# A change to a kernel

A Trainium2 kernel in raw Bass for eight cores. Each change is traced through the code before it is run; then its result is given, and at the end why.

## The inputs

From the reference program:

~~~python
D_MODEL = 2048
BATCH = 1
SEQ = 256
DEPTH = 1
CHUNK = 64
N_META = 16
MIX_DIM = D_MODEL
MLA_HEADS = 8
D_NOPE = 128
D_ROPE = 64
D_QK = D_NOPE + D_ROPE
D_V = 128
Q_RANK = 384
KV_RANK = 512
ROPE_THETA = 10000.0
ATTN_DIM = MLA_HEADS * D_V
Q_BLOCK = 128
CONV_DIM = MIX_DIM - ATTN_DIM
CONV_WIDTH = 3
IN_DIM = Q_RANK + KV_RANK + D_ROPE + 3 * CONV_DIM
PEER_HEADS = 8
N_KEYS = 128
N_EXPERTS = N_KEYS * N_KEYS
D_KEY = 256
D_HALF = D_KEY // 2
PEER_TOPK = 16
PEER_BLOCK = 128
DEEPNORM_ALPHA = (2.0 * DEPTH) ** 0.25
DEEPNORM_BETA = (8.0 * DEPTH) ** -0.25
EPS = 1e-5
NEG_INF = -1e30
kernel_name = "hybrid_mla_shortconv_peer_deepnorm"
_drawn_inputs = setup_inputs
def setup_inputs(seed: int = 0) -> dict:
    key = jax.random.key(seed)
    ks = jax.random.split(key, 24)
    f32 = jnp.float32
    def nrm(k, shape, scale):
        return jax.random.normal(k, shape, f32) * scale
    def gain(k, shape):
        return 1.0 + 0.02 * jax.random.normal(k, shape, f32)
    return {
        "x": nrm(ks[0], (BATCH, SEQ, D_MODEL), 1.0),
        "meta_tokens": nrm(ks[1], (N_META, D_MODEL), 1.0),
        "ln0_g": gain(ks[2], (D_MODEL,)),
        "ln0_b": nrm(ks[3], (D_MODEL,), 0.02),
        "w_in": nrm(ks[4], (DEPTH, D_MODEL, IN_DIM), D_MODEL ** -0.5),
        "q_norm_g": gain(ks[5], (DEPTH, Q_RANK)),
        "kv_norm_g": gain(ks[6], (DEPTH, KV_RANK)),
        "w_uq": nrm(ks[7], (DEPTH, Q_RANK, MLA_HEADS * D_QK), Q_RANK ** -0.5),
        "w_ukv": nrm(ks[8], (DEPTH, KV_RANK, MLA_HEADS * (D_NOPE + D_V)), KV_RANK ** -0.5),
        "conv_w": nrm(ks[9], (DEPTH, CONV_WIDTH, CONV_DIM), CONV_WIDTH ** -0.5),
        "attn_out_g": gain(ks[10], (DEPTH, ATTN_DIM)),
        "conv_out_g": gain(ks[11], (DEPTH, CONV_DIM)),
        "w_o": nrm(ks[12], (DEPTH, MIX_DIM, D_MODEL), MIX_DIM ** -0.5 * DEEPNORM_BETA),
        "ln1_g": gain(ks[13], (DEPTH, D_MODEL)),
        "ln1_b": nrm(ks[14], (DEPTH, D_MODEL), 0.02),
        "peer_w_query": nrm(ks[15], (DEPTH, D_MODEL, PEER_HEADS * D_KEY), D_MODEL ** -0.5),
        "peer_sub_keys": nrm(ks[16], (DEPTH, 2, N_KEYS, D_HALF), D_HALF ** -0.5),
        "peer_u": nrm(ks[17], (DEPTH, N_EXPERTS, D_MODEL), D_MODEL ** -0.5),
        "peer_v": nrm(ks[18], (DEPTH, N_EXPERTS, D_MODEL), DEEPNORM_BETA),
        "ln2_g": gain(ks[19], (DEPTH, D_MODEL)),
        "ln2_b": nrm(ks[20], (DEPTH, D_MODEL), 0.02),
    }
def setup_inputs(seed=0):
    import zlib
    import numpy as np
    out = dict(_drawn_inputs(seed))
    spreads = {}
    factors = {}
    for name, (base, spread) in spreads.items():
        noise = np.random.default_rng([zlib.crc32(name.encode()), seed]).standard_normal(out[name].shape)
        drawn = base * np.exp(spread * noise) if base else spread * noise
        out[name] = __import__('jax').numpy.asarray(drawn.astype(out[name].dtype))
    for name, factor in factors.items():
        out[name] = (out[name] * factor).astype(out[name].dtype)
    return out
~~~

## The kernel

This version passes the check below. Parts that the changes do not touch are left out, as marked.

~~~python
from contextlib import ExitStack
import numpy as np
import concourse.bass as bass
from concourse import mybir
ALU = mybir.AluOpType
ACT = mybir.ActivationFunctionType
AX = mybir.AxisListType
F32 = mybir.dt.float32
U32 = mybir.dt.uint32
I32 = mybir.dt.int32
P = 128
CORES = 8
D = 2048
KT = D // P
SEQ, META = 256, 16
L = META + SEQ
T = SEQ // CORES
J = P // T
W = D // J
PREV = 2
HEADS, D_NOPE, D_ROPE, D_V = 8, 128, 64, 128
HALF = D_ROPE // 2
D_QK = D_NOPE + D_ROPE
Q_RANK, KV_RANK = 384, 512
QT, KVT = Q_RANK // P, KV_RANK // P
HPG = HEADS // J
CONV_DIM = 1024
CT = CONV_DIM // P
CONV_W = 3
CHUNK = 64
OFF_KR = Q_RANK + KV_RANK
OFF_B = OFF_KR + D_ROPE
OFF_C = OFF_B + CONV_DIM
OFF_H = OFF_C + CONV_DIM
PEER_HEADS, N_KEYS, D_HALF, TOPK = 8, 128, 128, 16
BATCHES = PEER_HEADS // J
TILES = BATCHES * TOPK
ALPHA = 2.0 ** 0.25
EPS = 1e-5
SCALE = float(D_QK) ** -0.5
NEG = -2.0 ** 100
THETA = 10000.0
KEY_TILES = [(0, P), (P, P), (2 * P, META)]
KV_W = KV_RANK + D_ROPE + Q_RANK
RING = 15
PAIRS = RING // 2
BN = 6
QUARTER_W = W // 4
MOST_W = W - QUARTER_W
WARM_MATMULS = 6
class Columns:
    def __init__(self, *fields):
        self.at, self.width = {}, 0
        for name, n in fields:
            self.at[name] = (self.width, n)
            self.width += n
    def cut(self, array, name, parts=P):
        lo, n = self.at[name]
        return array[0:parts, lo:lo + n]
EARLY = Columns(("ident", P), ("same_token", P), ("block_mask", J), ("ln0_gT", KT), ("ln0_bT", KT),
                ("conv_w", CT * CONV_W), ("conv_g", CT))
ROWS = Columns(("ln0_g", W), ("ln0_b", W), ("kv_g", KV_RANK), ("q_g", Q_RANK), ("attn_g", HPG * D_V), ("mask", L),
               ("ln1_g", W), ("ln1_b", W), ("ln2_g", W), ("ln2_b", W))
MIDDLE = Columns(("key_cos", 3 * HALF), ("key_sin", 3 * HALF), ("q_cos", HALF), ("q_sin", HALF),
                 ("iota", TOPK), ("sub_keys", 2 * N_KEYS))
SPREADS = [(lo, min(512, ROWS.width - lo)) for lo in range(0, ROWS.width, 512)]
ROW_PARTS = J * len(SPREADS)
def order_of_tokens(core):
    own = META + core * T
    first = list(range(own - PREV, own + T))
    return first + [p for p in list(range(META, L)) + list(range(META)) if p not in first]
def constants(core):
    pos = np.array(order_of_tokens(core))
    p = np.arange(P)
    inv = (1.0 / (np.float32(THETA) ** (np.arange(0, D_ROPE, 2, dtype=np.float32) / D_ROPE))).astype(np.float32)
    def tables(positions):
        ang = positions.astype(np.float32)[:, None] * inv[None, :]
        return np.cos(ang), np.sin(ang)
    key_cos, key_sin = np.zeros((2, P, 3, HALF), np.float32)
    for t, (lo, n) in enumerate(KEY_TILES):
        key_cos[:n, t], key_sin[:n, t] = tables(pos[lo:lo + n])
    q_cos, q_sin = tables(META + core * T + p % T)
    chunk = np.where(pos < META, 0, (pos - META) // CHUNK + 1)
    mask = np.where(chunk <= core * T // CHUNK + 1, 0.0, NEG)
    return {
        "ident": np.eye(P), "same_token": p[:, None] % T == p[None, :] % T,
        "block_mask": p[:, None] // T == np.arange(J)[None, :],
        "mask": np.broadcast_to(mask, (J, L)), "key_cos": key_cos.reshape(P, -1), "key_sin": key_sin.reshape(P, -1),
        "q_cos": q_cos, "q_sin": q_sin, "iota": np.broadcast_to(np.arange(TOPK), (P, TOPK)),
    }
X_ORDER = (2, 0, 1)
STREAM = ([("x", t) for t in X_ORDER]
          + [item for i in range(KT // 2) for item in (("ch", 2 * i), ("ch", 2 * i + 1), ("kvq", i))]
          + [("uq", k) for k in range(QT)] + [("b", k) for k in range(KT // 2)] + [("uk", k) for k in range(2)]
          + [("uv", k) for k in range(2)] + [("wo", k) for k in range(KT)] + [("pq", k) for k in range(KT)])
N_LOADS = len(STREAM)
LATE = (TILES - 2, TILES - 1)
KEPT, FIRST_OWNER, LAST_OWNER, PERIOD = 12, 8, 27, 3
ENTRIES = tuple(range(FIRST_OWNER, TILES))
OWNERS = tuple(g for g in ENTRIES if g < KEPT or g <= LAST_OWNER and (g - KEPT) % PERIOD < PERIOD - 1)
N_ENTRIES, N_OWNERS = len(ENTRIES), len(OWNERS)
KEPT_OWNERS = KEPT - FIRST_OWNER
FIRST_BATCH = TOPK - FIRST_OWNER
OWNER_SETS = (slice(0, KEPT_OWNERS), slice(KEPT_OWNERS, N_OWNERS, 2), slice(KEPT_OWNERS + 1, N_OWNERS, 2))
N_GROUPS = -(-N_ENTRIES // 4)
UNSKIPPED_DOTS = 6
ID0 = 8192.0
PLACE = {item: n for n, item in enumerate(STREAM)}
def build(nc, x_all, early_in, rows_in, middle_in, weights, peer_uv, out):
    ctx = ExitStack()
    def sb(name, shape, dt=F32):
        return ctx.enter_context(nc.sbuf_tensor(name, shape, dt))
    def sem(name):
        return ctx.enter_context(nc.semaphore(name))
    with ctx:
        ring = sb("ring", [P, RING, D])
        early, middle = sb("early", [P, EARLY.width]), sb("middle", [P, MIDDLE.width])
        rows_sb = sb("rows_sb", [P, ROWS.width])
        hT = sb("hT", [P, KT * L])
        own_h = sb("own_h", [P, W])
        stats, own_stats = sb("stats", [P, 3, J * BN]), sb("own_stats", [P, 2 * BN])
        spread_stats = sb("spread_stats", [P, J * 2 * BN])
        mv = sb("mv", [P, 4, 2])
        std, rstd = sb("std", [P, 4]), sb("rstd", [P, 1])
        ln0_scale = sb("ln0_scale", [P, 3, 2])
        ones, eps = sb("ones", [P, P]), sb("eps", [P, 1])
        y, tap = sb("y", [P, CT, T]), sb("tap", [P, CT, T])
        square = sb("square", [P, KV_RANK])
        mean_sq = sb("mean_sq", [P, 8])
        rms = sb("rms", [P, 8])
        ckv = sb("ckv", [P, 3, KV_RANK])
        krot, rope_a = sb("krot", [P, 3, D_ROPE]), sb("rope_a", [P, D_ROPE])
        cqn, cqT = sb("cqn", [T, Q_RANK]), sb("cqT", [P, QT, T])
        ckvT, krT = sb("ckvT", [P, KVT * L]), sb("krT", [D_ROPE, L])
        qn, qrot, qrope_a = sb("qn", [P, HPG, D_NOPE]), sb("qrot", [P, HPG, D_ROPE]), sb("qrope_a", [P, HPG, D_ROPE])
        qnT, qrT = sb("qnT", [P, HPG, P]), sb("qrT", [D_ROPE, HPG, P])
        qp, qpT = sb("qp", [P, HPG * KV_RANK]), sb("qpT", [P, KVT * HPG * P])
        prob = sb("prob", [P, HPG * L])
        smx = sb("smx", [P, HPG, 4])
        pT, pTm = sb("pT", [P, 2 * HPG * P]), sb("pTm", [META, HPG * P])
        on, mixA = sb("on", [P, HPG, D_V]), sb("mixA", [P, HPG, P])
        bsb, oc, mixC = sb("bsb", [P, CONV_DIM // J]), sb("oc", [P, CT, T]), sb("mixC", [P, CT, T])
        conv_rms = sb("conv_rms", [P, T])
        tv, ti = sb("tv", [P, 2, TOPK]), sb("ti", [P, 2, TOPK], U32)
        tif = sb("tif", [P, 2, TOPK])
        best, bi = sb("best", [P, TOPK]), sb("bi", [P, TOPK], U32)
        bhl, bhlf = sb("bhl", [P, 2, TOPK], U32), sb("bhlf", [P, 2, TOPK])
        key = sb("key", [P, 2, TILES])
        row_f, rows, late_rows = sb("row_f", [P, TILES]), sb("rows", [P, TILES], U32), sb("late_rows", [P, 6], U32)
        gate, gsum = sb("gate", [P, TILES]), sb("gsum", [P, 4])
        dot, acted = sb("dot", [P, TILES, 2]), sb("acted", [P, TILES, 2])
        count_i, count = sb("count_i", [P, N_KEYS + TILES], I32), sb("count", [P, N_KEYS + TILES])
        id_sum, gate_sum, partner = sb("id_sum", [P, TILES]), sb("gate_sum", [P, TILES]), sb("partner", [P, TILES])
        lower, higher, paired = sb("lower", [P, TILES]), sb("higher", [P, TILES]), sb("paired", [P, TILES])
        skipped, keep, owned = sb("skipped", [P, TILES]), sb("keep", [P, TILES]), sb("owned", [P, TILES])
        partner_i, partner_token = sb("partner_i", [P, TILES], U32), sb("partner_token", [P, TILES])
        def reuse(buffer, *shapes):
            lo = 0
            for shape in shapes:
                n, names = int(np.prod(shape)), "abc"[:len(shape)]
                yield buffer[:, lo:lo + n].rearrange(f"p ({' '.join(names)}) -> p {' '.join(names)}",
                                                     **dict(zip(names, shape)))
                lo += n
            assert lo <= buffer.shape[1]
        resid, h1, h1_alpha, spread, mixing, sc, sc2, pqT, cand = reuse(
            hT, (W,), (W,), (W,), (J, P), (TILES, T), (2, N_KEYS), (2, N_KEYS), (2, P), (TOPK * TOPK,))
        hot, cand2, pq = reuse(ckvT, (2, TOPK, TOPK), (TOPK * TOPK,), (2 * D_HALF,))
        h1T, gate_rows = reuse(qpT, (J, P), (N_OWNERS, T))
        key_distance, = reuse(own_h, (4, N_KEYS))
        key2_places = ([prob[:, n * 2 * N_KEYS:(n + 1) * 2 * N_KEYS] for n in range(2)]
                       + [square[:, n * 2 * N_KEYS:(n + 1) * 2 * N_KEYS] for n in range(2)])
        table = tap[:, :, :].rearrange("p c t -> p (c t)")
        h1_rows = rows_sb[:, 0:D]
        key1T_places = ([ckv[:, t, :] for t in range(3)] + [qp[:, n * 512:(n + 1) * 512] for n in range(2)]
                        + [rows_sb[:, D:D + 512]])
        iota, mine = count[:, 0:N_KEYS], count[:, N_KEYS:N_KEYS + TILES]
        row_chunks, row_blocks = square[0:ROW_PARTS, :], ckv[0:ROW_PARTS, :, :].rearrange("p t n -> p (t n)")
        csb, = reuse(pT, (W,))
        usb, = reuse(prob, (W,))
        meta_part, q_part = reuse(qp, (KV_RANK,), (Q_RANK + D_ROPE,))
        avT, = reuse(qp, (KVT, HPG * P))
        qp, = reuse(qp, (HPG, KV_RANK))
        pT, = reuse(pT, (2, HPG * P))
        key1T_places += [pT[:, 0, :]]
        prob, = reuse(prob, (HPG, L))
        hT = hT[:, :].rearrange("p (k n) -> p k n", k=KT)
        ckvT = ckvT[:, :].rearrange("p (m n) -> p m n", m=KVT)
        qpT = qpT[:, :].rearrange("p (m n) -> p m n", m=KVT)
        psum = ctx.enter_context(nc.psum_tensor("psum", [P, 8 * 512], F32))
        ps = [psum[:, b * 512:(b + 1) * 512] for b in range(8)]
        partner_h1 = psum[:, 4 * 512:8 * 512]
        out_rows = psum[:, QUARTER_W:QUARTER_W + W]
        out_most, out_rest = out_rows[:, 0:MOST_W], out_rows[:, MOST_W:W]
        ident, same_token = EARLY.cut(early, "ident"), EARLY.cut(early, "same_token")
        landed = [sem(f"landed{s}") for s in range(RING)]
        gathered = [sem(f"gathered{s}") for s in range(PAIRS)]
        late_u_landed = [sem(f"late_u{g}_landed") for g in LATE]
        next_to_last_v_landed, last_v_landed = sem("next_to_last_v_landed"), [sem(f"last_v{h}_landed") for h in range(3)]
        early_loaded, rows_loaded, middle_loaded = sem("early_loaded"), sem("rows_loaded"), sem("middle_loaded")
        blocks_made, rows_spread, rows_copied = sem("blocks_made"), sem("rows_spread"), sem("rows_copied")
        used = {kind: sem(f"{kind}_used") for kind in ("ch", "kvq", "uq", "b", "uk", "uv", "wo", "pq", "u", "v")}
        vec_step = sem("vec_step")
        eps_set, var_ready, rooted = sem("eps_set"), sem("var_ready"), sem("rooted")
        ln0_scaled, x_normed_act, x_normed_dve = sem("ln0_scaled"), sem("x_normed_act"), sem("x_normed_dve")
        own_picked, own_ready = sem("own_picked"), sem("own_ready")
        stats_spread, stats_folded = sem("stats_spread"), sem("stats_folded")
        h_turned, hT_even, hT_odd = sem("h_turned"), sem("hT_even"), sem("hT_odd")
        c_copied, u_ready, u_turned, conv_done = sem("c_copied"), sem("u_ready"), sem("u_turned"), sem("conv_done")
        kv_done, q_parted, meta_parted = sem("kv_done"), sem("q_parted"), sem("meta_parted")
        folded, squared = sem("folded"), sem("squared")
        cq_ready, cq_turned, cqT_ready = sem("cq_ready"), sem("cq_turned"), sem("cqT_ready")
        ckv_ready, krot_ready, k_turned = sem("ckv_ready"), sem("krot_ready"), sem("k_turned")
        kT_act, kT_dve = sem("kT_act"), sem("kT_dve")
        qn_ready, qr_ready, q_turned, qnT_ready, qrT_ready = (sem("qn_ready"), sem("qr_ready"), sem("q_turned"),
                                                              sem("qnT_ready"), sem("qrT_ready"))
        qp_act, qp_dve, qp_turned = sem("qp_act"), sem("qp_dve"), sem("qp_turned")
        qpT_act, qpT_dve = sem("qpT_act"), sem("qpT_dve")
        scored, shifted, exped, p_ready = sem("scored"), sem("shifted"), sem("exped"), sem("p_ready")
        p_turned, pT_copied, pTm_copied = sem("p_turned"), sem("pT_copied"), sem("pTm_copied")
        av_done, av_act, av_dve = sem("av_done"), sem("av_act"), sem("av_dve")
        o_squared, o_summed, o_normed, o_turned, mixA_ready = (sem("o_squared"), sem("o_summed"), sem("o_normed"),
                                                               sem("o_turned"), sem("mixA_ready"))
        b_copied, b_turned, oc_squared, oc_summed, mixC_ready = (sem("b_copied"), sem("b_turned"), sem("oc_squared"),
                                                                 sem("oc_summed"), sem("mixC_ready"))
        spread_ready = sem("spread_ready")
        h1_ready, h1_turned, h1T_act, h1T_dve, h1_spread = (sem("h1_ready"), sem("h1_turned"), sem("h1T_act"),
                                                            sem("h1T_dve"), sem("h1_spread"))
        pq_copied, pq_turned, pqT_copied, keyed, sc_copied = (sem("pq_copied"), sem("pq_turned"), sem("pqT_copied"),
                                                              sem("keyed"), sem("sc_copied"))
        best_shifted, gate_exped, rows_ready, gated = (sem("best_shifted"), sem("gate_exped"), sem("rows_ready"),
                                                       sem("gated"))
        gelu_done, mixing_ready = sem("gelu_done"), sem("mixing_ready")
        most_done = sem("most_done")
        counted, count_ready, h1_copied = sem("counted"), sem("count_ready"), sem("h1_copied")
        keys_ready, key_distant, key2_made = sem("keys_ready"), sem("key_distant"), sem("key2_made")
        key1_made = {batch: sem(f"key1_made{batch}") for batch in range(BATCHES)}
        tabled, key1_turned, key1T_copied = sem("tabled"), sem("key1_turned"), sem("key1T_copied")
        table_copied, looked_up, lookup_read = sem("table_copied"), sem("looked_up"), sem("lookup_read")
        token_rows_ready, token_rows_turned = sem("token_rows_ready"), sem("token_rows_turned")
        token_rowsT_copied, mixing_joined = sem("token_rowsT_copied"), sem("mixing_joined")
        partner_h1_ready = sem("partner_h1_ready")
        out_ready, stored = sem("out_ready"), sem("stored")
        def pair(g):
            lo = 2 * (g % PAIRS)
            return ring[:, lo:lo + 2, :].rearrange("p s n -> p (s n)")
        def slot(kind, k, width=D):
            if kind in ("u", "v"):
                return pair(k)[:, 0:D] if kind == "u" else pair(k)[:, D:2 * D]
            return ring[:, PLACE[kind, k] % RING, 0:width]
        spare_slot = ring[:, RING - 1, :]
        token_rows = spare_slot[:, 0:N_OWNERS * P].rearrange("p (i n) -> p i n", i=N_OWNERS)
        def key1(n):
            at = (n - FIRST_BATCH) % TOPK
            return spare_slot[:, at * N_KEYS:(at + 1) * N_KEYS]
        def key1T(n):
            return key1T_places[n // 4][:, (n % 4) * P:(n % 4 + 1) * P]
        def token_rowsT(i):
            return key1T_places[i // 4][:, (i % 4) * P:(i % 4 + 1) * P]
        def wait_landed(eng, kind, k):
            n = PLACE[kind, k]
            eng.wait_ge(landed[n % RING], 16 * (n // RING + 1))
        def wait_gathered(eng, g):
            eng.wait_ge(gathered[g % PAIRS], 16 * (g // PAIRS + 1))
        def wait_slot_free(eng, n):
            if n >= RING:
                kind, k = STREAM[n - RING]
                if kind == "x":
                    eng.wait_ge(hT_odd, KT // 2)
                else:
                    eng.wait_ge(used[kind], k + 1)
        def wait_pair_free(eng, g):
            if g >= PAIRS:
                eng.wait_ge(used["v"], g - PAIRS + 1)
            else:
                latest = max(n for n in range(N_LOADS) if n % RING in (2 * g, 2 * g + 1))
                kind, k = STREAM[latest]
                eng.wait_ge(used[kind], k + 1)
        spread_banks = (0, 1, 2, 4, 5, 6, 7, 0, 1)
        assert len(spread_banks) == len(SPREADS)
        def ch_part(k, which, g):
            return slot("ch", k).rearrange("p (w g n) -> p w g n", w=2, g=2)[:, which, g]
        def kvq_part(k, lo, n):
            return slot("kvq", k // 2, 2 * KV_W).rearrange("p (k n) -> p k n", k=2)[:, k % 2, lo:lo + n]
# ... lines 284 to 301 left out
        def _(pool):
# ... lines 303 to 306 left out
            def number(tiles, first):
                lo, step, n = N_KEYS + tiles[0], tiles[1] - tiles[0], len(tiles)
                nc.gpsimd.iota(count_i[:, lo:lo + step * (n - 1) + 1:step], [[P, n]], base=int(ID0) + P * first,
                               channel_multiplier=1).then_inc(counted, 1)
            nc.gpsimd.iota(count_i[:, :], [[1, N_KEYS + TILES]], base=0, channel_multiplier=0).then_inc(counted, 1)
            pool.wait_ge(counted, 1)
            number(OWNERS[0:KEPT_OWNERS], 0)
            number(OWNERS[KEPT_OWNERS::2], KEPT_OWNERS)
            number(OWNERS[KEPT_OWNERS + 1::2], KEPT_OWNERS + len(OWNERS[KEPT_OWNERS::2]))
            between = tuple(range(KEPT + 2, LAST_OWNER + 2, PERIOD))
            beyond = tuple(g for g in range(LAST_OWNER + 1, TILES) if g not in between)
            number(between, N_OWNERS)
            number(beyond, N_OWNERS + len(between))
            pool.wait_ge(counted, 6)
            nc.gpsimd.tensor_copy(count[:, :], count_i[:, :]).then_inc(count_ready, 1)
            def gather(o, pieces, index, done):
                source = peer_uv.rearrange("e (h n) -> (e h) n", h=pieces) if pieces > 1 else peer_uv[:, :]
                pool.indirect_dma_start(o, None, source, bass.IndirectOffsetOnAxis(ap=index, axis=0),
                                        bounds_check=pieces * N_KEYS * N_KEYS - 1, oob_is_err=False).then_inc(done, 16)
            for g in range(LATE[0]):
                if g == 0:
                    pool.wait_ge(rows_ready, 1)
                elif g == KEPT:
                    pool.wait_ge(rows_ready, 2)
                wait_pair_free(pool, g)
# ... lines 332 to 341 left out
        def _(pe):
            mm = nc.tensor.matmul
            def rows_of(j, n=T):
                return slice(j * n, (j + 1) * n)
            def fold_stats(bank, count, width):
                pe.wait_ge(stats_spread, count)
                mm(ps[bank][:, 0:width], same_token, spread_stats[:, 0:width], start=True, stop=True
                   ).then_inc(stats_folded, 1)
            def spread_rows(n):
                lo, w = SPREADS[n]
                if spread_banks[n] in spread_banks[:n]:
                    pe.wait_ge(rows_copied, spread_banks.index(spread_banks[n]) + 1)
                mm(ps[spread_banks[n]][:, 0:w], row_blocks[:, n * P:(n + 1) * P], row_chunks[:, 0:w],
                   start=True, stop=True).then_inc(rows_spread, 1)
# ... lines 356 to 374 left out
            def conv_inputs(k):
                pe.wait_ge(hT_even if k % 2 == 0 else hT_odd, k // 2 + 1)
                wait_landed(pe, "ch", k)
                for which in range(2):
                    for g in range(2):
                        last = mm(ps[which][rows_of(g, 64), :], hT[:, k, 0:64], ch_part(k, which, g),
                                  start=k == 0, stop=k == KT - 1)
                last.then_inc(used["ch"], 1)
            def latent(k):
                wait_landed(pe, "kvq", k // 2)
                for t in range(2):
                    mm(ps[4 + t][:, :], hT[:, k, t * P:(t + 1) * P], kvq_part(k, 0, KV_RANK),
                       start=k == 0, stop=k == KT - 1)
                    last = mm(ps[2][:, t * D_ROPE:(t + 1) * D_ROPE], hT[:, k, t * P:(t + 1) * P],
                              kvq_part(k, KV_RANK, D_ROPE), start=k == 0 and t == 0, stop=k == KT - 1 and t == 1)
                if k == KT - 1:
                    last.then_inc(kv_done, 1)
            def latent_quarters(i):
                first, final = i == 0, i == KT // J - 1
                for what, bank, at, lo, n, tokens in (
                        ("ckv", 6, 0, 0, KV_RANK, slice(L - T, L)),
                        ("q", 7, 0, KV_RANK + D_ROPE, Q_RANK, slice(PREV, PREV + T)),
                        ("kr", 7, Q_RANK, KV_RANK, D_ROPE, slice(L - T, L))):
                    for j in range(J):
                        k = J * i + j
                        last = mm(ps[bank][rows_of(j), at:at + n], hT[:, k, tokens], kvq_part(k, lo, n),
                                  start=first and what != "kr", stop=final and what != "q")
                        if what == "kr" and j % 2 == 1:
                            last.then_inc(used["kvq"], 1)
# ... lines 404 to 414 left out
            def gate_b(i):
                wait_landed(pe, "b", i)
                if i == 0:
                    pe.wait_ge(c_copied, 1)
                w = slot("b", i).rearrange("p (k j n) -> p k j n", k=2, j=J)
                for kk in range(2):
                    k = 2 * i + kk
                    for j in range(J):
                        last = mm(ps[0][rows_of(j), 0:CONV_DIM // J], hT[:, k, PREV:PREV + T], w[:, kk, j],
                                  start=k == 0, stop=k == KT - 1)
                last.then_inc(used["b"], 1)
# ... lines 426 to 514 left out
            pe.wait_ge(pT_copied, 1)
            pe.wait_ge(pTm_copied, 1)
            for m in range(KVT):
                o = ps[6 + m // 2][:, (m % 2) * HPG * P:(m % 2 + 1) * HPG * P]
                for t, (lo, n) in enumerate(KEY_TILES):
                    last = mm(o, ckv[0:n, t, m * P:(m + 1) * P], pT[:, t, :] if t < 2 else pTm[:, :],
                              start=t == 0, stop=t == 2)
                if m % 2 == 1:
                    last.then_inc(av_done, 1)
            def project(n):
                wait_landed(pe, "wo", n)
                for j in range(J):
                    if n < CT:
                        stat = mixC[:, n, :]
                    else:
                        h = n - CT
                        stat = mixA[:, h % HPG, (h // HPG) * T:(h // HPG + 1) * T]
                    last = mm(ps[1][rows_of(j), :], stat, slot("wo", n)[:, j * W:(j + 1) * W],
                              start=False, stop=n == KT - 1)
                last.then_inc(used["wo"], 1)
            pe.wait_ge(av_act, 1)
            pe.wait_ge(av_dve, 1)
            for i in range(HPG):
                for m in range(KVT):
                    if i == 0 and m % 2 == 0:
                        wait_landed(pe, "uv", m // 2)
                    w = slot("uv", m // 2).rearrange("p (m h n) -> p m h n", m=2, h=HEADS)[:, m % 2]
                    for j in range(J):
                        last = mm(ps[2][rows_of(j), i * D_V:(i + 1) * D_V],
                                  avT[:, m, i * P + j * T:i * P + (j + 1) * T], w[:, HPG * j + i],
                                  start=m == 0, stop=m == KVT - 1)
                    if i == HPG - 1 and m % 2 == 1:
                        last.then_inc(used["uv"], 1)
            mm(ps[1][:, :], ident, own_h[:, :], start=True, stop=False)
            pe.wait_ge(mixC_ready, 1)
            project(0)
            project(1)
            pe.wait_ge(o_squared, 1)
            mm(ps[3][:, 0:1], same_token, mean_sq[:, 4:5], start=True, stop=True).then_inc(o_summed, 1)
            project(2)
            project(3)
            pe.wait_ge(o_normed, 1)
            for i in range(HPG):
                last = nc.tensor.transpose(ps[3][:, P + i * P:P + (i + 1) * P], on[:, i, :], ident)
            last.then_inc(o_turned, 1)
            for n in range(4, CT):
                project(n)
            pe.wait_ge(mixA_ready, 1)
            for n in range(CT, KT):
                project(n)
            fold_stats(3, 1, J * BN)
            pe.wait_ge(h1_ready, 1)
            for m in range(J):
                last = nc.tensor.transpose(ps[2 + m // 2][:, (m % 2) * P:(m % 2 + 1) * P], h1[:, m * P:(m + 1) * P],
                                           ident)
            last.then_inc(h1_turned, 1)
            def query(n):
                wait_landed(pe, "pq", n)
                batch, i = n // (KT // 2), n % (KT // 2)
                w = slot("pq", n).rearrange("p (k j n) -> p k j n", k=2, j=J)
                for kk in range(2):
                    k = 2 * i + kk
                    for j in range(J):
                        last = mm(ps[batch][rows_of(j), 0:2 * D_HALF], h1T[:, k % J, (k // J) * T:(k // J + 1) * T],
                                  w[:, kk, j], start=k == 0, stop=k == KT - 1)
                last.then_inc(used["pq"], 1)
            def turn_query(batch):
                pe.wait_ge(pq_copied, batch + 1)
                if batch:
                    pe.wait_ge(sc_copied, batch)
                for c in range(2):
                    last = nc.tensor.transpose(ps[3][:, c * P:(c + 1) * P], pq[:, c * D_HALF:(c + 1) * D_HALF], ident)
                last.then_inc(pq_turned, 1)
            def score_keys(batch):
                pe.wait_ge(pqT_copied, batch + 1)
                sub = MIDDLE.cut(middle, "sub_keys")
                for c in range(2):
                    last = mm(ps[3][:, (2 + c) * P:(3 + c) * P], pqT[:, c, :], sub[:, c * N_KEYS:(c + 1) * N_KEYS],
                              start=True, stop=True)
                last.then_inc(keyed, 1)
            pe.wait_ge(h1T_act, 1)
            pe.wait_ge(h1T_dve, 1)
            for n in range(KT // 2):
                query(n)
            turn_query(0)
            query(KT // 2)
            score_keys(0)
            pe.wait_ge(spread_ready, 1)
            for j in range(J):
                last = mm(ps[4 + j][:, :], spread[:, j, :], h1, start=True, stop=True)
            last.then_inc(h1_spread, 1)
            def add_to_table(n):
                batch = ENTRIES[n] // TOPK
                pe.wait_ge(key1_made[batch], n + 1 - batch * FIRST_BATCH)
                pe.wait_ge(key2_made, 2 * (n + 1))
                mm(ps[2][:, 0:2 * N_KEYS], key1(n), key2_places[n % 4], start=n == 0, stop=n == N_ENTRIES - 1
                   ).then_inc(tabled, 1)
                group = n // 4
                if n % 4 == 0 and group >= 4:
                    pe.wait_ge(key1T_copied, group - 3)
                nc.tensor.transpose(ps[4 + group % 4][:, (n % 4) * P:(n % 4 + 1) * P], key1(n), ident
                                    ).then_inc(key1_turned, 1)
            def look_up(n):
                pe.wait_ge(key1T_copied, n // 4 + 1)
                if n >= 2:
                    pe.wait_ge(lookup_read, n - 1)
                width = 2 * N_KEYS if ENTRIES[n] in OWNERS else N_KEYS
                mm(ps[2 + n % 2][:, 0:width], key1T(n), table[:, 0:width], start=True, stop=True
                   ).then_inc(looked_up, 1)
            for n in range(KT // 2 + 1, KT - 1):
                query(n)
            pe.wait_ge(h1_copied, J)
            for n in range(FIRST_BATCH // 2):
                add_to_table(n)
            query(KT - 1)
            turn_query(1)
            score_keys(1)
            for n in range(FIRST_BATCH // 2, N_ENTRIES):
                add_to_table(n)
            mm(out_most, ident, h1_alpha[:, 0:MOST_W], start=True, stop=False)
            mm(out_rest, ident, h1_alpha[:, MOST_W:W], start=True, stop=False)
            def v_part(g, j, lo, n):
                return slot("v", g).rearrange("p (q j n) -> p j q n", q=4, j=J)[:, j, lo:lo + n]
            def turn_token_rows():
                pe.wait_ge(token_rows_ready, len(OWNER_SETS))
                for i in range(N_OWNERS):
                    group = i // 4
                    if i % 4 == 0 and group >= 2:
                        pe.wait_ge(token_rowsT_copied, group - 1)
                    nc.tensor.transpose(ps[2 + group % 2][:, (i % 4) * P:(i % 4 + 1) * P], token_rows[:, i, :], ident
                                        ).then_inc(token_rows_turned, 1)
            def spread_partner_h1(i):
                if i:
                    pe.wait_ge(used["u"], OWNERS[i - 1] + 1)
                else:
                    pe.wait_ge(token_rowsT_copied, -(-N_OWNERS // 4))
                for j in range(J):
                    last = mm(ps[4 + j][:, :], token_rowsT(i)[rows_of(j), :], h1_rows[rows_of(j), j * 512:(j + 1) * 512],
                              start=True, stop=True)
                last.then_inc(partner_h1_ready, 1)
            for g in range(TILES - 1):
                if g == UNSKIPPED_DOTS - 1:
                    pe.wait_ge(table_copied, 1)
                    pe.wait_ge(sc_copied, 2)
                    look_up(0)
                    look_up(1)
                elif g == UNSKIPPED_DOTS:
                    for n in range(2, N_ENTRIES):
                        look_up(n)
                    turn_token_rows()
                elif g == OWNERS[0] - 1:
                    spread_partner_h1(0)
                if g in OWNERS:
                    i = OWNERS.index(g)
                    if i + 1 < N_OWNERS:
                        spread_partner_h1(i + 1)
                    pe.wait_ge(mixing_joined, i + 1)
                else:
                    pe.wait_ge(mixing_ready, g + 1)
                if g in LATE:
                    pe.wait_ge(next_to_last_v_landed, 16)
                else:
                    wait_gathered(pe, g)
                for j in range(J):
                    mm(out_most[rows_of(j), :], mixing[:, g, :], v_part(g, j, 0, 3), start=False, stop=False)
                for j in range(J):
                    last = mm(out_rest[rows_of(j), :], mixing[:, g, :], v_part(g, j, 3, 1), start=False, stop=False)
                last.then_inc(used["v"], 1)
                if g == LATE[0] - 1:
                    for n in range(WARM_MATMULS):
                        mm(ps[2][:, 0:W // 2], ident, h1_alpha[:, 0:W // 2], start=True, stop=True)
            g = TILES - 1
            pe.wait_ge(mixing_ready, g + 1)
            pe.wait_ge(last_v_landed[0], 16)
            for j in range(J):
                mm(out_most[rows_of(j), 0:W // 2], mixing[:, g, :], v_part(g, j, 0, 2), start=False, stop=False)
            pe.wait_ge(last_v_landed[1], 16)
            for j in range(J):
                last = mm(out_most[rows_of(j), W // 2:], mixing[:, g, :], v_part(g, j, 2, 1), start=False, stop=True)
            last.then_inc(most_done, 1)
            pe.wait_ge(last_v_landed[2], 16)
            for j in range(J):
                last = mm(out_rest[rows_of(j), :], mixing[:, g, :], v_part(g, j, 3, 1), start=False, stop=True)
            last.then_inc(used["v"], 1)
            fold_stats(3, 2, J * 2 * BN)
        @block.scalar
        def _(act):
            act.dma_start(early[:, :], early_in[:, :]).then_inc(early_loaded, 16)
            act.dma_start(row_chunks[:, :], rows_in[:, :]).then_inc(rows_loaded, 16)
            def copy_rows(n):
                lo, w = SPREADS[n]
                act.wait_ge(rows_spread, n + 1)
                nc.scalar.copy(rows_sb[:, lo:lo + w], ps[spread_banks[n]][:, 0:w]).then_inc(rows_copied, 1)
            def root(o, mean_square, scale=1.0):
                nc.scalar.activation(o, mean_square, ACT.Sqrt, scale=scale, bias=eps[0:o.shape[0], :]
                                     ).then_inc(rooted, 1)
            def deviation(norm, col, parts=P):
                act.wait_ge(var_ready, norm)
                root(std[0:parts, col:col + 1], mv[0:parts, col, 1:2])
            act.wait_ge(eps_set, 1)
            for n, (t, copies) in enumerate(zip(X_ORDER, (range(0, 5), range(5, 7), range(7, 9)))):
                deviation(n + 1, t, KEY_TILES[t][1])
                if t == 0:
                    act.wait_ge(ln0_scaled, 1)
                    nc.scalar.activation(slot("x", 0), slot("x", 0), ACT.Identity, scale=ln0_scale[:, 0, 0:1],
                                         bias=ln0_scale[:, 0, 1:2]).then_inc(x_normed_act, 1)
                for c in copies:
                    copy_rows(c)
            act.wait_ge(early_loaded, 16)
            g0, b0 = EARLY.cut(early, "ln0_gT"), EARLY.cut(early, "ln0_bT")
            for k in range(0, KT, 2):
                act.wait_ge(h_turned, k + 1)
                nc.scalar.activation(hT[:, k, :], ps[4 + k % 4][:, 0:L], ACT.Identity, scale=g0[:, k:k + 1],
                                     bias=b0[:, k:k + 1]).then_inc(hT_even, 1)
            def mean_square(src, dim, col, done, parts=P):
                nc.scalar.activation(square[0:parts, 0:src.shape[-1]], src, ACT.Square, scale=float(dim) ** -0.5,
                                     accum_out=mean_sq[0:parts, col:col + 1]).then_inc(done, 1)
            act.wait_ge(used["kvq"], KT // 2)
            nc.scalar.copy(q_part, ps[7][:, 0:Q_RANK + D_ROPE]).then_inc(q_parted, 1)
            nc.scalar.copy(csb, ps[0][:, :]).then_inc(c_copied, 1)
            act.wait_ge(folded, 1)
            for n, (src, dim, col, parts) in enumerate((
                    (ps[7][0:T, 0:Q_RANK], Q_RANK, 3, T), (ps[4], KV_RANK, 0, P), (ps[5], KV_RANK, 1, P),
                    (ps[6][0:META, :], KV_RANK, 2, META))):
                if col == 2:
                    act.wait_ge(folded, 3)
                mean_square(src, dim, col, squared, parts)
                act.wait_ge(squared, n + 1)
                root(rms[0:parts, col:col + 1], mean_sq[0:parts, col:col + 1])
            act.wait_ge(cq_turned, 1)
            nc.scalar.copy(cqT[:, :, :], ps[7][:, 0:QT * T].rearrange("p (k n) -> p k n", k=QT)).then_inc(cqT_ready, 1)
            act.wait_ge(used["uq"], QT)
            nc.scalar.copy(qn[:, :, :], ps[7][:, 0:HPG * D_QK].rearrange("p (i n) -> p i n", i=HPG)[:, :, 0:D_NOPE]
                           ).then_inc(qn_ready, 1)
            for m in (0, 2):
                act.wait_ge(k_turned, m + 1)
                nc.scalar.copy(ckvT[:, m, :], ps[2 + m][:, 0:L]).then_inc(kT_act, 1)
            act.wait_ge(q_turned, 1)
            nc.scalar.copy(qnT[:, :, :], ps[6][:, 0:HPG * P].rearrange("p (i n) -> p i n", i=HPG)
                           ).then_inc(qnT_ready, 1)
            act.wait_ge(used["b"], KT // 2)
            nc.scalar.copy(bsb[:, :], ps[0][:, 0:CONV_DIM // J]).then_inc(b_copied, 1)
            act.wait_ge(used["uk"], 2)
            nc.scalar.copy(qp[:, 0, :], ps[6][:, :]).then_inc(qp_act, 1)
            act.wait_ge(qp_turned, 1)
            nc.scalar.copy(qpT[:, :, 0:P], ps[6][:, :].rearrange("p (m n) -> p m n", m=KVT)).then_inc(qpT_act, 1)
            for i in range(HPG):
                act.wait_ge(shifted, i + 1)
                nc.scalar.activation(prob[:, i, :], prob[:, i, :], ACT.Exp, bias=smx[:, i, 1:2], scale=SCALE,
                                     accum_out=smx[:, i, 2:3]).then_inc(exped, 1)
            act.wait_ge(p_turned, 1)
            nc.scalar.copy(pT[:, :, :], ps[4][:, :].rearrange("p (t n) -> p t n", t=2)).then_inc(pT_copied, 1)
            act.wait_ge(oc_summed, 1)
            root(conv_rms[:, :], ps[0][:, 2 * P:2 * P + T], 1.0 / CONV_DIM)
            act.wait_ge(av_done, 1)
            nc.scalar.copy(avT[:, 0:2, :], ps[6][:, :].rearrange("p (m n) -> p m n", m=2)).then_inc(av_act, 1)
            act.wait_ge(used["uv"], 2)
            mean_square(ps[2][:, 0:HPG * D_V], HEADS * D_V, 4, o_squared)
            act.wait_ge(o_summed, 1)
            root(rms[:, 4:5], ps[3][:, 0:1])
            deviation(4, 3)
            act.wait_ge(h1_turned, 1)
            nc.scalar.copy(h1T[:, 0:2, :], ps[2][:, 0:2 * P].rearrange("p (m n) -> p m n", m=2)).then_inc(h1T_act, 1)
            def queries(batch):
                act.wait_ge(used["pq"], (batch + 1) * KT // 2)
                if batch:
                    act.wait_ge(pq_turned, batch)
                nc.scalar.copy(pq[:, :], ps[batch][:, 0:2 * D_HALF]).then_inc(pq_copied, 1)
                act.wait_ge(pq_turned, batch + 1)
                if batch:
                    act.wait_ge(keyed, batch)
                nc.scalar.copy(pqT, ps[3][:, 0:2 * P].rearrange("p (c n) -> p c n", c=2)
                               ).then_inc(pqT_copied, 1)
            def softmax_gate(batch):
                act.wait_ge(best_shifted, batch + 1)
                nc.scalar.activation(gate[:, batch * TOPK:(batch + 1) * TOPK], best[:, :], ACT.Exp, bias=gsum[:, 0:1], scale=1.0,
                                     accum_out=gsum[:, 1:2]).then_inc(gate_exped, 1)
            queries(0)
            act.wait_ge(h1_spread, 1)
            for j in range(J):
                nc.scalar.copy(h1_rows[:, j * 512:(j + 1) * 512], ps[4 + j][:, :]).then_inc(h1_copied, 1)
            softmax_gate(0)
            queries(1)
            softmax_gate(1)
            def copy_key1T(group):
                n = min(4, N_ENTRIES - 4 * group)
                act.wait_ge(key1_turned, 4 * group + n)
                nc.scalar.copy(key1T_places[group][:, 0:n * P], ps[4 + group % 4][:, 0:n * P]).then_inc(key1T_copied, 1)
            for group in range(FIRST_BATCH // 4):
                copy_key1T(group)
            act.wait_ge(keys_ready, 2)
            act.wait_ge(count_ready, 1)
            for n in range(FIRST_BATCH, N_ENTRIES):
                g, i = ENTRIES[n], n - FIRST_BATCH
                if n >= TOPK:
                    act.wait_ge(key1_turned, n - TOPK + 1)
                nc.scalar.activation(key_distance[:, i % 2, :], iota, ACT.Abs, scale=-1.0, bias=key[:, 0, g:g + 1]
                                     ).then_inc(key_distant, 1)
                act.wait_ge(key_distant, i + 1)
                nc.scalar.activation(key1(n), key_distance[:, i % 2, :], ACT.Relu, scale=-1.0, bias=ones[:, 0:1]
                                     ).then_inc(key1_made[1], 1)
# ... lines 816 to 819 left out
            for g in range(TILES):
# ... lines 821 to 826 left out
                act.wait_ge(used["u"], g + 1)
                n = 2 if g in OWNERS else 1
                nc.scalar.activation(acted[:, g, 0:n], dot[:, g, 0:n], ACT.Gelu).then_inc(gelu_done, 1)
                act.wait_ge(gelu_done, g + 1)
# ... lines 831 to 838 left out
        def _(dve):
            steps = [0]
            def step(ins):
                steps[0] += 1
                ins.then_inc(vec_step, 1)
            def settle():
                dve.wait_ge(vec_step, steps[0])
            def link(ins):
                step(ins)
                settle()
            roots = [0]
            def rooted_next():
                roots[0] += 1
                dve.wait_ge(rooted, roots[0])
            def spread_own(width):
                mask = EARLY.cut(early, "block_mask")
                shape = [P, J, width]
                nc.vector.tensor_tensor(spread_stats[:, 0:J * width].rearrange("p (j s) -> p j s", j=J),
                                        own_stats[:, 0:width].unsqueeze(1).to_broadcast(shape),
                                        mask.unsqueeze(2).to_broadcast(shape), ALU.mult).then_inc(stats_spread, 1)
            def block_norm(o, src, g, b, bank, count, done, width, pieces=1):
                dve.wait_ge(stats_folded, count)
                nc.vector.bn_aggr(mv[:, 3, :], ps[bank][:, 0:J * width]).then_inc(var_ready, 1)
                dve.wait_ge(var_ready, 3 + count)
                cuts = [slice(n * W // pieces, (n + 1) * W // pieces) for n in range(pieces)]
                step(nc.vector.scalar_tensor_tensor(out=resid, in0=src, scalar=mv[:, 3, 0:1], in1=g,
                                                    op0=ALU.subtract, op1=ALU.mult))
                rooted_next()
                link(nc.vector.reciprocal(rstd[:, :], std[:, 3:4]))
                for cut in cuts:
                    nc.vector.scalar_tensor_tensor(out=o[:, cut], in0=resid[:, cut], scalar=rstd[:, 0:1], in1=b[:, cut],
                                                   op0=ALU.mult, op1=ALU.add).then_inc(done, 1)
            def row_stats(t):
                n = KEY_TILES[t][1]
                wait_landed(dve, "x", t)
                for c in range(J):
                    step(nc.vector.bn_stats(stats[0:n, t, c * BN:(c + 1) * BN],
                                            slot("x", t)[0:n, c * 512:(c + 1) * 512]))
                settle()
                nc.vector.bn_aggr(mv[0:n, t, :], stats[0:n, t, :]).then_inc(var_ready, 1)
            def row_scale(t):
                n = KEY_TILES[t][1]
                rooted_next()
                link(nc.vector.reciprocal(ln0_scale[0:n, t, 0:1], std[0:n, t:t + 1]))
                if t == 0:
                    nc.vector.tensor_scalar(ln0_scale[:, t, 1:2], mv[:, t, 0:1], ln0_scale[:, t, 0:1], -1.0,
                                            ALU.mult, ALU.mult).then_inc(ln0_scaled, 1)
                else:
                    nc.vector.tensor_scalar(slot("x", t)[0:n], slot("x", t)[0:n], mv[0:n, t, 0:1],
                                            ln0_scale[0:n, t, 0:1], ALU.subtract, ALU.mult).then_inc(x_normed_dve, 1)
# ... lines 889 to 923 left out
            def rotate(o, other, src, cos, sin, done):
                lo, hi = slice(0, HALF), slice(HALF, D_ROPE)
                for half, other_half in ((lo, hi), (hi, lo)):
                    step(nc.vector.tensor_tensor(o[..., half], src[..., half], cos, ALU.mult))
                    step(nc.vector.tensor_tensor(other[..., half], src[..., other_half], sin, ALU.mult))
                settle()
                nc.vector.tensor_tensor(o[..., lo], o[..., lo], other[..., lo], ALU.subtract).then_inc(done, 1)
                nc.vector.tensor_tensor(o[..., hi], o[..., hi], other[..., hi], ALU.add).then_inc(done, 1)
            def rotate_keys(t, raw):
                n = KEY_TILES[t][1]
                if t:
                    dve.wait_ge(krot_ready, 2 * t)
                cos, sin = (MIDDLE.cut(middle, name, n)[:, t * HALF:(t + 1) * HALF] for name in ("key_cos", "key_sin"))
                rotate(krot[0:n, t, :], rope_a[0:n, :], raw, cos, sin, krot_ready)
            def rms_norm(o, src, col, gain, done, parts=P):
                rooted_next()
                link(nc.vector.reciprocal(rms[0:parts, col:col + 1], rms[0:parts, col:col + 1]))
                nc.vector.scalar_tensor_tensor(out=o, in0=src, scalar=rms[0:parts, col:col + 1], in1=gain,
                                               op0=ALU.mult, op1=ALU.mult).then_inc(done, 1)
# ... lines 943 to 1021 left out
            def top16(values, indices, src, spare):
                link(nc.vector.max(values[:, 0:8], src))
                step(nc.vector.max_index(indices[:, 0:8], values[:, 0:8], src))
                link(nc.vector.match_replace(spare, values[:, 0:8], src, -3.0e38))
                link(nc.vector.max(values[:, 8:16], spare))
                step(nc.vector.max_index(indices[:, 8:16], values[:, 8:16], spare))
            def pick(batch):
# ... lines 1029 to 1062 left out
                if batch == 0:
                    nc.vector.tensor_copy(rows[:, 0:KEPT], row_f[:, 0:KEPT]).then_inc(rows_ready, 1)
                dve.wait_ge(gate_exped, batch + 1)
                link(nc.vector.reciprocal(gsum[:, 2:3], gsum[:, 1:2]))
# ... lines 1067 to 1071 left out
            def make_key2(n):
                g = ENTRIES[n]
                if n >= 4:
                    dve.wait_ge(tabled, n - 3)
                for c, weight in enumerate((mine, gate)):
                    nc.vector.tensor_scalar(key2_places[n % 4][:, c * N_KEYS:(c + 1) * N_KEYS], iota, key[:, 1, g:g + 1],
                                            weight[:, g:g + 1], ALU.is_equal, ALU.mult).then_inc(key2_made, 1)
# ... lines 1079 to 1088 left out
            def weigh(g):
                if g in LATE:
                    dve.wait_ge(late_u_landed[g - LATE[0]], 16)
                else:
                    wait_gathered(dve, g)
                owner = g in OWNERS
                ins = nc.vector.scalar_tensor_tensor(
                    out=spare_slot if owner else slot("u", g), in0=slot("u", g),
                    scalar=1.0 if g < KEPT else keep[:, g:g + 1], in1=h1_rows, op0=ALU.mult, op1=ALU.mult,
                    accum_out=dot[:, g, 0:1])
                if not owner:
# ... lines 1100 to 1102 left out
            def weigh_for_partner(g):
                dve.wait_ge(partner_h1_ready, OWNERS.index(g) + 1)
                settle()
                nc.vector.scalar_tensor_tensor(
                    out=slot("u", g), in0=slot("u", g), scalar=1.0, in1=partner_h1, op0=ALU.mult, op1=ALU.mult,
                    accum_out=dot[:, g, 1:2]).then_inc(used["u"], 1)
# ... lines 1109 to 1112 left out
            for n, g in enumerate(ENTRIES):
                dve.wait_ge(looked_up, n + 1)
                sums = ((id_sum, 0), (gate_sum, N_KEYS)) if g in OWNERS else ((id_sum, 0),)
                for total, lo in sums:
                    ins = nc.vector.scalar_tensor_tensor(out=key_distance[:, 2 * (n % 2) + lo // N_KEYS, :], in0=iota,
# ... lines 1118 to 1141 left out
            link(tt(skipped[:, :], skipped[:, :], paired[:, :], ALU.mult))
            link(stt(out=row_f[:, KEPT:], in0=skipped[:, KEPT:], scalar=float(N_KEYS * N_KEYS), in1=row_f[:, KEPT:],
                     op0=ALU.mult, op1=ALU.add))
            step(ts(late_rows[:, 0:2], row_f[:, LATE[0]:TILES], 2.0, None, ALU.mult))
# ... lines 1146 to 1149 left out
            settle()
            nc.vector.tensor_copy(rows[:, KEPT:], row_f[:, KEPT:]).then_inc(rows_ready, 1)
            step(ts(keep[:, :], skipped[:, :], -1.0, 1.0, ALU.mult, ALU.add))
            step(tt(owned[:, :], owned[:, :], paired[:, :], ALU.mult))
# ... lines 1154 to 1157 left out
            def at_tiles(array, c):
                tiles = OWNERS[OWNER_SETS[c]]
                return array[:, tiles[0]:tiles[-1] + 1:tiles[1] - tiles[0]]
            for c, owner_set in enumerate(OWNER_SETS):
                grid = [P, len(OWNERS[owner_set]), J, T]
                tt(token_rows[:, owner_set, :].rearrange("p m (j t) -> p m j t", j=J),
                   iota[:, 1:T + 1].unsqueeze(1).unsqueeze(1).to_broadcast(grid),
# ... lines 1165 to 1169 left out
            for c, owner_set in enumerate(OWNER_SETS):
                grid = [P, len(OWNERS[owner_set]), T]
                step(tt(gate_rows[:, owner_set, :], token_rows[:, owner_set, 0:T],
                        at_tiles(gate_sum, c).unsqueeze(2).to_broadcast(grid), ALU.mult))
            for g in range(UNSKIPPED_DOTS, TILES):
                if g == OWNERS[0]:
                    dve.wait_ge(token_rows_turned, N_OWNERS)
                    settle()
                weigh(g)
                if g - 1 in OWNERS:
                    dve.wait_ge(mixing_ready, g)
                    stt(out=mixing[:, g - 1, :], in0=gate_rows[:, OWNERS.index(g - 1), :],
                        scalar=acted[:, g - 1, 1:2], in1=mixing[:, g - 1, :], op0=ALU.mult, op1=ALU.add
                        ).then_inc(mixing_joined, 1)
                if g in OWNERS:
                    weigh_for_partner(g)
            dve.wait_ge(most_done, 1)
# ... lines 1187 to 1192 left out
def kernel(**inputs):
# ... lines 1194 to 1197 left out
    def joined(table, names, parts):
        return np.ascontiguousarray(np.concatenate([np.asarray(table[n], np.float32).reshape(parts, -1)
                                                    for n in names], axis=1))
    def everywhere(v):
        return np.broadcast_to(v, (J, v.size))
    def row_chunks(rows):
        padded = np.zeros((J, len(SPREADS), 512), np.float32)
        for c, (lo, w) in enumerate(SPREADS):
            padded[:, c, 0:w] = rows[:, lo:lo + w]
        return np.ascontiguousarray(padded.transpose(1, 0, 2).reshape(ROW_PARTS, 512))
    def k_pairs(w):
        return w.reshape(KT // 2, 2, P, -1).transpose(0, 2, 1, 3).reshape(KT // 2, P, -1)
# ... lines 1210 to 1240 left out
    ap = {n: nc.dram_tensor(f"in_{n}", v.shape, F32, kind="ExternalInput").ap() for n, v in maps[0].items()}
    out = nc.dram_tensor("out", (P, W), F32, kind="ExternalOutput").ap()
# ... lines 1243 to 1249 left out
~~~

## The check

Each version is built for the chip and then run in the instruction-level simulator with its race detector on. The run must end, and the outputs must be finite and agree with the reference within bounds. A version can fail by a data race, a semaphore race, a deadlock, NaN or inf, wrong values, a read of memory that it has not written, or a refusal by the build. The simulator fills memory that was never written with NaN and refuses most reads of bytes that still belong to an earlier tile.

## Change 1, to the kernel above

~~~diff
--- before.py
+++ after.py
@@ -95,7 +95,7 @@
           + [("uv", k) for k in range(2)] + [("wo", k) for k in range(KT)] + [("pq", k) for k in range(KT)])
 N_LOADS = len(STREAM)
 LATE = (TILES - 2, TILES - 1)
-KEPT, FIRST_OWNER, LAST_OWNER, PERIOD = 12, 8, 27, 3
+KEPT, FIRST_OWNER, LAST_OWNER, PERIOD = 12, 6, 25, 3
 ENTRIES = tuple(range(FIRST_OWNER, TILES))
 OWNERS = tuple(g for g in ENTRIES if g < KEPT or g <= LAST_OWNER and (g - KEPT) % PERIOD < PERIOD - 1)
 N_ENTRIES, N_OWNERS = len(ENTRIES), len(OWNERS)
~~~

### Trace

1. The diff has one hunk with one line. FIRST_OWNER goes from 8 to 6 and LAST_OWNER from 27 to 25. It reaches ENTRIES, OWNERS, N_ENTRIES, N_OWNERS, KEPT_OWNERS, FIRST_BATCH, OWNER_SETS and N_GROUPS. Through those it reaches the `number` iotas, key1 slots, key1T places, token_rows, gate_rows, PSUM banks 2 to 7, and the PE and DVE tile loops.

2. Constants. J = 4, BATCHES = 2, TILES = 32.
   - Before: ENTRIES 8..31 (24); OWNERS 8..11 plus 12,13,15,16,18,19,21,22,24,25,27 (15).
   - After: ENTRIES 6..31 (26); OWNERS 6..11 plus 12,13,15,16,18,19,21,22,24,25 (16). KEPT_OWNERS = 6, FIRST_BATCH = 10, N_GROUPS = 7.

3. Do the buffers still hold these?
   - token_rows takes 16*128 = 2048 columns, exactly the 2048 of `spare_slot`.
   - `gate_rows` takes 16*32 = 512 after h1T's 512. qpT has KVT*HPG*P = 4*2*128 = 1024, so the assert in `reuse` holds exactly.
   - key1T group 6 holds min(4, 26-24) = 2 entries, 256 columns. The seventh place is `pT[:, 0, :]`, 256 columns wide. Its earlier readers, the attention matmuls, precede `av_done`, for which ACT waits before it reaches `copy_key1T`.

   All fit.

4. Are the `number` patterns regular? The owner calls cover 6..11 step 1, then 12,15,18,21,24 and 13,16,19,22,25 with bases 0, 6 and 11. `between` is range(14, 27, 3) = 14,17,20,23,26, and `beyond` is 27..31. Bases 16 and 21 give 26 distinct blocks. The counts remain five calls plus the first iota, which meets `pool.wait_ge(counted, 6)`. The largest id is below 8192 + 26*128 = 11520, exact in fp32. How the ids are decoded is left out.

5. Does the table stage stall? `key1(n)` uses (n-10)%16: n=0 is slot 6, n=10 slot 0, n=16 slot 6 again. ACT then waits `key1_turned >= 1`, which closes the reuse. PE adds n=0..4 before `query(KT - 1)`. DVE's key2 for n=9 needs tabled 6, so it must wait for PE to pass `score_keys(1)`. That part of PE needs ACT's `queries(1)` and an sc copy of batch 0, not key2 for n=9, so the printed lines form no cycle. Group 6 goes to bank 6 after key1T_copied 3; the copies of groups from 2 on are in lines left out.

6. PE tile loop, first trips. The branches are one chain:
   `if g == UNSKIPPED_DOTS - 1:` tests 5; `elif g == UNSKIPPED_DOTS:` tests 6; `elif g == OWNERS[0] - 1:` tests 5 after the change, and 7 before it.
   Can the third branch still run? At g=5 the first branch is taken, with look_up(0) and look_up(1), so the third is skipped. At g=6 the second is taken. For any other g the third is false. So `spread_partner_h1(0)` is never emitted. Before the change, g=7 took it.

7. Is owner 0's spread supplied elsewhere? The only other call is `spread_partner_h1(i + 1)` under `if g in OWNERS`, with i starting at 0. It therefore supplies 1..15 only. Its first call comes at g=6, for owner 1, after look_ups 2..25 and `turn_token_rows()`. It begins with `pe.wait_ge(used["u"], OWNERS[i - 1] + 1)` for i=1, that is used["u"] >= 7.

8. DVE side. Tiles 0..5 are weighed before the late loop and bring used["u"] to at most 6. In `for g in range(UNSKIPPED_DOTS, TILES)` the first trip is g=6 = OWNERS[0]. It waits `token_rows_turned` 16, which PE supplies. `weigh(6)` writes spare_slot; the body under `if not owner` is left out, but tile 6 is an owner and still has to pass `weigh_for_partner(6)`. That function starts with `dve.wait_ge(partner_h1_ready, OWNERS.index(g) + 1)`, i.e. 1, and only its later instruction has the owner's `.then_inc(used["u"], 1)`.

9. Closing the cycle: DVE waits for partner_h1_ready 1, whose first increment now comes from the spread for owner 1. PE waits for used["u"] 7 before that spread. The seventh increment stands behind DVE's wait. Neither engine's later instructions can pass its own wait, so both stop. ACT's wait for `used["u"]` at g=6 stops too, and the output is never completed.

10. Could something else be met first? The shapes examined fit, and the PSUM reuse around bank 6 is guarded. A wrong partner value or a race on partner_h1 would require DVE to get past its wait, which it cannot. The left-out parts of weigh and pick would have to supply an increment of partner_h1_ready or a seventh one of `used["u"]`; the first semaphore is incremented by the PE matmul printed in `spread_partner_h1`, and the owner's increment of the second is the one printed in `weigh_for_partner`.

11. Ranking: the lost first spread is certain on every schedule, and nothing earlier was found to fail. The forecast is a hang at the first owner tile, g=6, between PE and DVE.

Verdict before the run: it deadlocks (chance of passing: 3 in 100).

### Result

The version deadlocked.

~~~text
DeadlockException: Deadlock detected!
simulate(): machine quiescent with 33 timeline(s) still parked — deadlock:
  core 0 I-1416: parked on SemWait { wait: SyncWait { sync_type: semaphore, id: 142, ant_name: Some("u_used"), wait_mode: sem_ge_imm, wait_value: Some(7), wait_reg: None }, receive_overhead_ns: 29 }
  core 0 I-187: parked on SemWait { wait: SyncWait { sync_type: semaphore, id: 242, ant_name: Some("out_ready"), wait_mode: sem_ge_imm, wait_value: Some(1), wait_reg: None }, receive_overhead_ns: 0 }
  core 0 I-1992: parked on SemWait { wait: SyncWait { sync_type: semaphore, id: 142, ant_name: Some("u_used"), wait_mode: sem_ge_imm, wait_value: Some(7), wait_reg: None }, receive_overhead_ns: 8 }
[cut]
~~~

## Trying a fix

Steps 6 to 9 found this fault. The two `u_used` waits for 7 fit PE before owner 1's spread and ACT at tile 6, and `out_ready` 1 stays unmet downstream. The other parked waits, including DVE's on `partner_h1_ready`, are cut. Owner 0's spread must follow `turn_token_rows()`.

~~~diff
--- before.py
+++ after.py
@@ -663,5 +663,5 @@
                         look_up(n)
                     turn_token_rows()
-                elif g == OWNERS[0] - 1:
+                if g == max(OWNERS[0] - 1, UNSKIPPED_DOTS):
                     spread_partner_h1(0)
                 if g in OWNERS:
~~~

At g=6 PE now turns the token rows, spreads owner 0, and only then waits for `used["u"]` 7 before owner 1. DVE gets `partner_h1_ready` 1 and supplies that seventh count. The spread still waits for four `token_rowsT_copied` counts and adds no storage. The main risk is a second fault in left-out decoding or copying lines, with 16 owners and `spare_slot` exactly full. A pass is likely. Chance of passing: 85 in 100.

The patched version passed the check.

The run confirms the cure: with owner 0's spread in the g=6 trip, the program ended and its values agreed with the reference. It was not run on a chip. The left-out decoding and copying lines that the forecast named as its main risk caused no failure. The patch keeps both new constants, removes no wait and would place the spread at 7 again for FIRST_OWNER 8. No other printed place needs the same mend.

## Why change 1 failed

The rule comes from the code: in an `if`/`elif` chain a one-time call is emitted only if its condition holds at an index that no earlier branch takes. The kernel before change 1 was protected by OWNERS[0] - 1 = 7, outside the first two branches. A chip would hang too (not run): the Trainium skill, on debugging hangs, names unsatisfiable semaphore waits as a cause.

The trace in hindsight. The forecast was right, for the right cause. Step 6 decided it, by testing the third branch against the first at g=5; steps 7 to 9 closed the cycle. Step 3 gives an incomplete guard for `pT[:, 0, :]`: ACT waits for `av_done` at 1, which the matmuls of m = 1 give, while those of m = 2 and 3 still read pT. ACT's later `act.wait_ge(used["uv"], 2)` covers them, because the PE gives that count after all of these matmuls. Recounted: 26 entries, 16 owners, FIRST_BATCH 10, 7 groups, ids up to 11519, token_rows 2048 columns, and qpT 512 + 512 = 1024.

Steps 5, 8 and 10 lean partly on left-out lines: the copies of later key1 groups, the increment under `if not owner`, and the rest of `weigh` and `pick`. The message agrees with step 8's count of at most 6 before the first owner tile. The patched version keeps the same constants, so the space, `number` and key1 reuse questions of steps 3 to 5 caused no failure in the simulator.

To carry over. When a constant that positions a one-time call in an `if`/`elif` chain over a loop index changes, evaluate every condition with the new values and confirm that no earlier branch takes the index, then find who waits for that call's increment.
